# A change to a kernel

A Trainium2 kernel in Tile. Each change is traced through the code before it is run; then its result is given, and at the end why.

## The inputs

From the reference program:

~~~python
D_MODEL = 1024
BATCH = 1
SEQ = 1024
DEPTH = 1
DEC_BATCH = 1
DEC_SEQ = 32
PAST_LEN = 512
CHUNK = 64
D_MIX = D_MODEL
D_CONV = D_MIX // 2
D_RET = D_MIX - D_CONV
N_RET_HEADS = 4
HEAD_DIM = D_RET // N_RET_HEADS
CONV_WIDTH = 31
D_FF = 2816
ROPE_THETA = 10000.0
EPS = 1e-6
D_IN = 2 * D_CONV + 4 * D_RET
kernel_name = "hybrid_conformer_retention_stream_step"
_first_inputs = setup_inputs
_narrow_inputs = setup_inputs
~~~

The reference program's inputs, by name, type and shape:

~~~text
x_prompt: float32 [1, 1024, 1024]
x_sample: float32 [1, 32, 1024]
state_conv: float32 [1, 1, 30, 512]
state_ret: float32 [1, 1, 4, 128, 128]
ffn1_norm_pre: float32 [1, 1024]
ffn1_w_gate: float32 [1, 1024, 2816]
ffn1_w_up: float32 [1, 1024, 2816]
ffn1_w_down: float32 [1, 2816, 1024]
ffn1_norm_post: float32 [1, 1024]
mix_norm_pre: float32 [1, 1024]
w_in: float32 [1, 1024, 3072]
conv_w: float32 [1, 31, 512]
conv_b: float32 [1, 512]
conv_ln_g: float32 [1, 512]
conv_ln_b: float32 [1, 512]
ret_gn_g: float32 [1, 512]
w_out: float32 [1, 1024, 1024]
mix_norm_post: float32 [1, 1024]
ffn2_norm_pre: float32 [1, 1024]
ffn2_w_gate: float32 [1, 1024, 2816]
ffn2_w_up: float32 [1, 1024, 2816]
ffn2_w_down: float32 [1, 2816, 1024]
ffn2_norm_post: float32 [1, 1024]
~~~

## The kernel

This version passes the check below.

~~~python
import heapq
from contextlib import ExitStack
import numpy as np
import concourse.bass as bass
import concourse.tile as tile
from concourse import mybir
from concourse._compat import with_exitstack
F32 = mybir.dt.float32
F32R = mybir.dt.float32r
AF = mybir.ActivationFunctionType
ALU = mybir.AluOpType
P = 128
D = 1024
KD = D // P
FF = 2816
NF = FF // P
NP = NF // 2
TS = 32
TP = 1024
T = TS + TP
PAST = 512
Q = 264
HT = 2 * Q
GAP = 30
NCV = 4
CW = 31
H = 4
EPS = 1e-6
GAMMA = [1.0 - 2.0 ** (-5 - h) for h in range(H)]
NG, GW = 6, 88
RCH = [[(0, TS), (32, 124), (156, 124), (280, 124), (404, 124)],
       [(0, 106), (106, 106), (212, 106), (318, 105), (423, 105)]]
DBLK = [(0, 1), (1, 2), (3, 2), (5, 2), (7, 4)]
VEC = {}
_o = 0
for _n, _w in (("f1pre", 8), ("f1post", 8), ("mpre", 8), ("mpost", 8), ("f2pre", 8), ("f2post", 8),
               ("cw", NCV * CW), ("cb", NCV), ("lg", NCV), ("lb", NCV), ("gn", H), ("zc", H), ("ex", H)):
    VEC[_n] = _o
    _o += _w
NVEC = _o
WBUFS = 7
FBUFS = 4
TAP_STEP = 1.0
RET_DELAY = (6.0, 11.0, 4.0, 5.0)
SPREAD = 5.0
NORM_DELAY = (2.0, 3.0)
BEGIN_DELAY = 14.0
SPILL_STEP = (1.4, 2.8, 5.6, 9.0)
POST_STEP = 3.0
MAKE_STEP = (4.5, 9.0)
KEEP_DELAY = 5.0
NEXT_DELAY = (16.0, 3.0)
MM_US = 0.124
@with_exitstack
def layer_kernel(ctx: ExitStack, tc: tile.TileContext, a: dict, o: dict):
    nc = tc.nc
    PS = bass.MemoryType.PSUM
    cst = ctx.enter_context(tc.tile_pool(name="cst", bufs=1))
    tp = ctx.enter_context(tc.tile_pool(name="tp", bufs=8))
    wp = ctx.enter_context(tc.tile_pool(name="wp", bufs=WBUFS))
    fp = ctx.enter_context(tc.tile_pool(name="fp", bufs=FBUFS))
    sml = ctx.enter_context(tc.tile_pool(name="sml", bufs=2))
    psm = ctx.enter_context(tc.tile_pool(name="psm", bufs=1, space=PS))
    pss = ctx.enter_context(tc.tile_pool(name="pss", bufs=2, space=PS))
    drm = ctx.enter_context(tc.tile_pool(name="drm", bufs=1, space=bass.MemoryType.DRAM))
    vec = cst.tile([P, NVEC], F32, name="vec")
    idn = cst.tile([P, P], F32, name="idn")
    one = cst.tile([P, P], F32, name="one")
    msk = cst.tile([P, P], F32, name="msk")
    mhalf = cst.tile([P, 8], F32, name="mhalf")
    uid = [0]
    def nm(s):
        uid[0] += 1
        return f"{s}_{uid[0]}"
    now = [0.0]
    pend = []
    def at(t, fn):
        uid[0] += 1
        heapq.heappush(pend, (t, uid[0], fn))
    def later(dt, fn):
        at(now[0] + dt, fn)
    def advance(dt):
        now[0] += dt
        while pend and pend[0][0] <= now[0]:
            heapq.heappop(pend)[2]()
    def held(ins):
        if last_mm:
            tc.add_manual_dep(ins.ins, last_mm[0], mybir.DependencyInfo(
                mybir.DependencyClass.NoSync, mybir.DependencyReason.SCHED_ONLY), reason="load")
    def load(out, in_):
        held(nc.sync.dma_start(out=out, in_=in_))
    last_mm = []
    def step():
        t, _, fn = heapq.heappop(pend)
        now[0] = max(now[0], t)
        fn()
    def flush():
        while pend:
            step()
    def col(name, i):
        return vec[:, VEC[name] + i:VEC[name] + i + 1]
    def ftile(s):
        return fp.tile([P, 8, Q], F32, name=nm(s), tag="f")
    def gtile(s):
        return fp.tile([P, 8, Q], F32, name=nm(s), tag="g", bufs=2)
    def flat(x):
        return x.rearrange("p s c -> p (s c)")
    def stt(n, s, tag="st"):
        return pss.tile([P, 512], F32, name=nm(s), tag=tag)[:, :n]
    def split(x, n, dve):
        hi = wp.tile([P, 4 * P], F32R, name=nm("whi"), tag="wh")[:, :n]
        lo = wp.tile([P, 4 * P], F32R, name=nm("wlo"), tag="wl")[:, :n]
        nc.scalar.activation(hi, x[:, :n], AF.Copy)
        (nc.vector if dve else nc.gpsimd).tensor_tensor(lo, x[:, :n], hi, ALU.subtract)
        return hi, lo
    def raw():
        return wp.tile([P, 4 * P], F32, name=nm("raw"), tag="raw", bufs=5)
    def fetch(t, src, i, nk):
        nc.sync.dma_start(out=t.rearrange("p (k c) -> p k c", k=nk), in_=src[:, i])
    def prep(src, nk, kind, dve_lo, late):
        ws = []
        def seven():
            n = nk * P
            w, keep = src if isinstance(src, tuple) else (src, None)
            a11, a12, a21, a22, s2 = (raw()[:, :n] for _ in range(5))
            for t, i in ((a11, 0), (a21, 1), (a22, 2), (a12, 3)):
                fetch(t, w, i, nk)
            yield
            s1 = wp.tile([P, 4 * P], F32, name=nm("s1"), tag="s1", bufs=1)[:, :n]
            v = nc.vector
            v.tensor_tensor(s1, a21, a22, ALU.add)
            v.tensor_tensor(s2, s1, a11, ALU.subtract)
            v.tensor_tensor(a21, a11, a21, ALU.subtract)
            yield
            for p, x in enumerate((a11, s1, a12, s2, a12, a22, a21)):
                if p == 4:
                    v.tensor_tensor(a12, a12, s2, ALU.subtract)
                if keep and p in (0, 2, 5):
                    pair = []
                    for from_, t in zip(keep, ("wh", "wl")):
                        y = wp.tile([P, 4 * P], F32R, name=nm("w" + t), tag=t)
                        load(y.bitcast(F32), from_[:, (0, None, 1, None, None, 3)[p]])
                        pair.append(y)
                    ws.append(tuple(pair))
                else:
                    ws.append(split(x, n, p in dve_lo))
                yield
        def packed():
            n = nk * P
            per = 4 // nk
            r = [raw() for _ in range((6 + per) // per)]
            a11, s1, a12, s2, s4, a22, s3 = (r[p // per][:, p % per * n:p % per * n + n] for p in range(7))
            for t, i in ((a11, 0), (s3, 1), (a22, 2), (a12, 3)):
                fetch(t, src, i, nk)
            yield
            v = nc.vector
            v.tensor_tensor(s1, s3, a22, ALU.add)
            v.tensor_tensor(s2, s1, a11, ALU.subtract)
            v.tensor_tensor(s4, a12, s2, ALU.subtract)
            v.tensor_tensor(s3, a11, s3, ALU.subtract)
            yield
            for p, x in enumerate(r):
                m = min(per, 7 - p * per) * n
                hi, lo = split(x, m, p in dve_lo)
                ws.extend((hi[:, o:o + n], lo[:, o:o + n]) for o in range(0, m, n))
                yield
        def plain():
            n = nk * P
            w, kept = src if isinstance(src, tuple) else (src, ())
            t = []
            def get():
                t.append(raw()[:, :n])
                fetch(t[-1], w, (0, 3, 1, 2)[len(t) - 1], nk)
            for p in range(3 if late else 4):
                get()
            yield
            yield
            for p in range(4):
                if len(t) == p:
                    get()
                pair = split(t[p], n, p in dve_lo)
                ws.append(pair)
                for to, x in zip(kept, pair):
                    later(KEEP_DELAY, lambda to=to, x=x, p=p: nc.sync.dma_start(out=to[:, p], in_=x.bitcast(F32)))
                yield
        def ready_made():
            for p in range(4):
                tags = ("wh", "wl") if p < 3 else ("raw", "raw")
                pair = []
                for x, t in zip(src, tags):
                    w = wp.tile([P, 4 * P], F32R, name=nm("w" + t), tag=t, **({"bufs": 5} if t == "raw" else {}))
                    load(w.bitcast(F32), x[:, p])
                    pair.append(w)
                ws.append(tuple(pair))
            yield
        return ws, {"seven": seven, "packed": packed, "plain": plain, "made": ready_made}[kind]()
    made_w, to_make = {}, []
    def kept(name):
        made_w[name] = tuple(drm.tile([P, 4, 4 * P], F32, name=nm("wm")) for _ in range(2))
        return made_w[name]
    def make_later(name, src):
        hi, lo = kept(name)
        to_make.extend((src, hi, lo, q) for q in (0, 1))
    def unit_once(name, src, visit):
        if name in made_w:
            unit(made_w[name], 4, [visit], kind="made")
        else:
            unit((src, kept(name)), 4, [visit], kind="plain")
    def make_weights(dt):
        if to_make:
            later(dt, lambda x=to_make.pop(0): make_pair(*x))
    def make_pair(src, hi, lo, q):
        n = 4 * P
        g = flat(fp.tile([P, 8, Q], F32R, name=nm("mk"), tag="g", bufs=2))
        x, h = g[:, 0:2 * n], g[:, 2 * n:4 * n]
        for i, b in enumerate(((0, 3), (1, 2))[q]):
            load(x[:, i * n:(i + 1) * n].bitcast(F32).rearrange("p (k c) -> p k c", k=4), src[:, b])
        def split2():
            nc.scalar.activation(h, x.bitcast(F32), AF.Copy)
            nc.gpsimd.tensor_tensor(x, x.bitcast(F32), h, ALU.subtract)
        def store():
            for to, v in ((hi, h), (lo, x)):
                nc.sync.dma_start(out=to[:, 2 * q:2 * q + 2], in_=v.bitcast(F32).rearrange("p (a c) -> p a c", a=2))
        later(MAKE_STEP[0], split2)
        later(MAKE_STEP[1], store)
    PART = ((0, 0), (1, 0), (0, 1), (1, 1), (0, 2), (1, 3), (1, 2))
    def differences(b, d):
        v = nc.vector
        v.tensor_tensor(d[:, 0], b[:, 3], b[:, 0], ALU.subtract)
        v.tensor_tensor(d[:, 1], b[:, 2], d[:, 0], ALU.subtract)
        v.tensor_tensor(d[:, 2], b[:, 2], b[:, 3], ALU.subtract)
        v.tensor_tensor(d[:, 3], b[:, 1], d[:, 1], ALU.subtract)
    def ttiles():
        return [tp.tile([P, n, Q], F32R, name=nm(t), tag=t) for t, n in (("tah", 3), ("tal", 3), ("tbh", 4), ("tbl", 4))]
    def seven(t):
        return [(t[2 * a][:, i], t[2 * a + 1][:, i]) for a, i in PART]
    def tbuild(b, d, dst, j, kp):
        t = ttiles()
        nc.scalar.activation(t[0], b[:, 0:3], AF.Copy)
        nc.vector.tensor_tensor(t[1], b[:, 0:3], t[0], ALU.subtract)
        def rest():
            differences(b, d)
            nc.scalar.activation(t[2], d, AF.Copy)
            nc.vector.tensor_tensor(t[3], d, t[2], ALU.subtract)
            dst[j][kp] = seven(t)
        return t, rest
    def tplain(b, dst, j, kp):
        hi = tp.tile([P, 4, Q], F32R, name=nm("tbh"), tag="tbh")
        lo = tp.tile([P, 4, Q], F32R, name=nm("tbl"), tag="tbl")
        nc.scalar.activation(hi, b, AF.Copy)
        nc.vector.tensor_tensor(lo, b, hi, ALU.subtract)
        dst[j][kp] = four(hi, lo)
    def four(hi, lo):
        return [(hi[:, i], lo[:, i]) for i in (0, 3, 1, 2)]
    def pieces(f):
        return f[:, 0:4:3], f[:, 1:3]
    def bank(s, bufs):
        return psm.tile([P, 512], F32, name=nm(s), tag=s, bufs=bufs)[:, :Q]
    def ready(tj, nk):
        while len(tj) < nk or None in [tj.get(k) for k in range(nk)]:
            step()
    def visit_plain(ws, tj, nk, evict, after, between, early=False):
        blocks = [(m, s) for m in (0, 1) for s in (0, 1)]
        def part(m, s, k, ps):
            w = slice(k * P, (k + 1) * P)
            for i in (0, 1):
                (wh, wl), (xh, xl) = ws[2 * m + i], tj[k][2 * i + s]
                for n, (l, r) in enumerate(((wh, xh), (wh, xl), (wl, xh))):
                    mm = nc.tensor.matmul(ps, l[:, w], r, start=k == 0 and i == 0 and n == 0,
                                          stop=k == nk - 1 and i == 1 and n == 2)
            last_mm[:] = [mm.ins.name]
            advance(6 * MM_US)
        def out(m, s):
            return bank(*(("px", 2) if s == 0 else ("py", 1) if m else ("pz", 1)))
        if early:
            ps = {}
            for k in range(nk):
                while k not in tj:
                    step()
                for b in blocks:
                    if k == 0:
                        ps[b] = out(*b)
                    part(*b, k, ps[b])
                between()
            for b in blocks:
                evict(*b, ps[b])
        else:
            ready(tj, nk)
            for b in blocks:
                ps = out(*b)
                for k in range(nk):
                    part(*b, k, ps)
                between()
                evict(*b, ps)
        after()
    def visit(ws, tj, nk, dst, acc, after, between):
        ready(tj, nk)
        def first(to, ps):
            if acc:
                nc.vector.tensor_tensor(to, to, ps, ALU.add)
            else:
                nc.scalar.activation(to, ps, AF.Copy)
        def add(to, ps):
            nc.vector.tensor_tensor(to, to, ps, ALU.add)
        def product(p, ps, start):
            for k in range(nk):
                w = slice(k * P, (k + 1) * P)
                (wh, wl), (xh, xl) = ws[p], tj[k][p]
                for i, (l, r) in enumerate(((wh, xh), (wh, xl), (wl, xh))):
                    mm = nc.tensor.matmul(ps, l[:, w], r, start=start and k == 0 and i == 0,
                                          stop=k == nk - 1 and i == 2, skip_group_check=True)
                last_mm[:] = [mm.ins.name]
                advance(3 * MM_US)
            between()
        x = bank("px", 2)
        product(0, x, True)
        first(dst[0], x)
        z = bank("pz", 1)
        product(1, z, True)
        first(dst[3], z)
        y = bank("py", 1)
        product(2, y, True)
        add(dst[0], y)
        product(3, x, False)
        first(dst[1], x)
        product(4, z, False)
        add(dst[1], z)
        y = bank("py", 1)
        product(5, y, True)
        first(dst[2], y)
        product(6, x, False)
        add(dst[3], x)
        add(dst[2], x)
        after()
    program = []
    def unit(src, nk, visits, dve_lo=(), kind="seven"):
        program.append((src, nk, visits, dve_lo, kind))
    trickle = []
    def run(opening):
        made = [prep(s, nk, kind, dl, n > 0 and program[n - 1][4] == "made") for n, (s, nk, _, dl, kind) in enumerate(program)]
        made.append(([], iter(())))
        next(made[0][1])
        opening()
        for _ in made[0][1]:
            pass
        next(made[1][1])
        for n, (src, nk, visits, _, kind) in enumerate(program):
            ws = made[n][0]
            nxt = made[n + 1][1]
            each = 4 if kind in ("plain", "made") else 7
            total = each * len(visits)
            if n + 1 < len(program):
                nkind = program[n + 1][4]
                pieces_ = {"seven": 7, "packed": (7 * program[n + 1][1] + 3) // 4, "plain": 4, "made": 1}[nkind]
                if nkind == kind == "seven":
                    plan = [max(0, total - 8 - (total > 7) * 3)] + [total - 7 + i for i in range(7)]
                else:
                    plan = [0] + [total - 1 - (pieces_ - 1 - i) * max(1, min(2, (total - 1) // pieces_)) for i in range(pieces_)]
            else:
                plan = []
            count = [0]
            def between():
                i = count[0]
                count[0] += 1
                for _ in range(plan.count(i)):
                    next(nxt, None)
                while trickle and trickle[0][0] <= now[0]:
                    trickle.pop(0)[1]()
            for before, tj, dst, acc, after in visits:
                if before:
                    before()
                if kind in ("plain", "made"):
                    visit_plain(ws, tj, nk, dst, after, between, acc)
                else:
                    visit(ws, tj, nk, dst(), acc, after, between)
            for _ in nxt:
                pass
            if n + 2 < len(program):
                next(made[n + 2][1])
            made[n] = None
    class Norm:
        def __init__(self, n, hold=False):
            self.n, self.got, self.hold = n, 0, hold
        def add(self, x, dt=0.0, sq=None):
            def first(sq=sq):
                if sq is None:
                    sq = fp.tile([P, 4, Q], F32, name=nm("sq"), tag="sq", bufs=1)
                nc.scalar.activation(sq, x, AF.Square)
                a, b = sq[:, 0:4:2], sq[:, 1:4:2]
                if self.got:
                    nc.vector.tensor_tensor(self.ss, self.ss, a, ALU.add)
                    nc.vector.tensor_tensor(self.ss, self.ss, b, ALU.add)
                else:
                    self.ss = fp.tile([P, 2, Q], F32, name=nm("ss"), tag="ss", bufs=2)
                    nc.vector.tensor_tensor(self.ss, a, b, ALU.add)
                self.got += 1
            if dt:
                later(dt, first)
            else:
                first()
        def finish(self, inv, mul, done, dt=NORM_DELAY):
            def first():
                assert self.got == self.n
                sp = stt(8, "sp")
                for g in range(NG):
                    s, c = divmod(g * GW, Q)
                    mm = nc.tensor.matmul(sp[:GW, g:g + 1], self.ss[:, s, c:c + GW], one[:, 0:1], start=True, stop=True)
                    if self.hold:
                        held(mm)
                v = sml.tile([P, 8], F32, name=nm("v"), tag="v")[:GW, :NG]
                r = sml.tile([P, 8], F32, name=nm("r"), tag="r")
                nc.vector.tensor_scalar(v, sp[:GW, :NG], inv / mul ** 2, EPS / mul ** 2, ALU.mult, ALU.add)
                nc.gpsimd.tensor_tensor(r[:GW, :NG], v, mhalf[:GW, :NG], ALU.pow)
                def second():
                    rb = self.ss
                    for s in range(2):
                        bc = stt(Q, "bc", "op")
                        for c in range(Q // GW):
                            g = s * (Q // GW) + c
                            nc.tensor.matmul(bc[:, c * GW:(c + 1) * GW], r[:GW, g:g + 1].to_broadcast([GW, P]), idn[:GW, :GW],
                                             start=True, stop=True)
                        nc.scalar.activation(rb[:, s], bc, AF.Copy)
                    done(rb)
                later(dt[1], second)
            later(dt[0], first)
    def half(j):
        return slice(j * HT, (j + 1) * HT)
    def two(x):
        return x.rearrange("p (s c) -> p s c", s=2)
    def groups(fs):
        return [f[:, 4 * i:4 * i + 4] for f in fs for i in (0, 1)]
    def pre_norm(j, bs, nrm, g, dst, also=None, plain=False, dt=NORM_DELAY, then=lambda: None, slow=False, keep=None):
        def done(rb):
            if keep is not None:
                keep["rb"] = rb
                later(0.1, lambda: go(rb))
            else:
                go(rb)
        def go(rb):
            if also is not None:
                ex = [tp.tile([P, 4, Q], F32R, name=nm("ex"), tag=t) for t in ("tbh", "tbl")]
            rest = []
            def scaled(kp, b):
                for i, x in enumerate(pieces(b)):
                    nc.vector.scalar_tensor_tensor(x, x, col(g, 2 * kp + i), rb, ALU.mult, ALU.mult)
                if plain:
                    tplain(b, dst, j, kp)
            for kp, b in enumerate(bs):
                if slow:
                    later(SPREAD * kp, lambda kp=kp, b=b: scaled(kp, b))
                    continue
                scaled(kp, b)
                if plain:
                    continue
                if kp % 2 == 0:
                    d = gtile("df")
                t, r = tbuild(b, d[:, 4 * (kp % 2):4 * (kp % 2) + 4], dst, j, kp)
                if also is not None:
                    hi, lo = (x[:, kp] for x in ex)
                    nc.scalar.activation(hi, b[:, 3], AF.Copy)
                    nc.vector.tensor_tensor(lo, b[:, 3], hi, ALU.subtract)
                    r11, r21, r22 = ((t[0][:, i], t[1][:, i]) for i in range(3))
                    also[j][kp] = [r11, (hi, lo), r21, r22]
                    rest.append(r)
                else:
                    r()
            for i, r in enumerate(rest):
                if keep is not None:
                    later(11.0 + 3.0 * i, r)
                else:
                    r()
            then()
        nrm.finish(1.0 / D, 1.0, done, dt)
    def residual(j, res):
        xs = []
        for k in range(KD):
            t = "tah" if k % 2 else "tal"
            xs.append(tp.tile([P, 3, Q], F32, name=nm("xs"), tag=t)[:, 0:2])
            load(flat(xs[k]), res[k, :, half(j)])
        return xs
    def post_norm(j, fs, nrm, xs, g, mul, out, gpre, dst, also=None, plain=False, slow=False):
        def done(rb):
            n2 = Norm(4)
            def pair(kp, b):
                for k, y in zip((2 * kp, 2 * kp + 1), pieces(b)):
                    nc.vector.scalar_tensor_tensor(y, y, col(g, k), rb, ALU.mult, ALU.mult)
                    nc.vector.tensor_tensor(y, y, xs[k], ALU.add)
                    nc.sync.dma_start(out=two(out[k, :, half(j)]), in_=y)
                if gpre is not None:
                    n2.add(b, 1.5 if slow else 2.5)
            for kp, b in enumerate(groups(fs)):
                if slow or gpre is not None:
                    later((SPREAD if slow else 2.5) * kp, lambda kp=kp, b=b: pair(kp, b))
                else:
                    pair(kp, b)
            if gpre is not None:
                pre_norm(j, groups(fs), n2, gpre, dst, also if j == 0 else None, plain,
                         (4 * SPREAD, 4.0) if slow else NEXT_DELAY, slow=slow)
        nrm.finish(1.0 / D, mul, done, (4.0, 4.0) if slow else NORM_DELAY)
    def ffn(xt, wgu, wdn, res, gpost, out, gpre, nxt, lead, first, key):
        hth = drm.tile([NP, 2, P, 7, Q], F32, name=nm("hth"))
        htl = drm.tile([NP, 2, P, 7, Q], F32, name=nm("htl"))
        hb = {}
        def up_unit(fp_, j):
            def gate_dst():
                f = hb[fp_, j] = ftile("h")
                return [f[:, i] for i in (0, 3, 1, 2)]
            def gate_after():
                f = hb[fp_, j]
                nc.scalar.activation(f[:, 0:4], f[:, 0:4], AF.Silu)
            def up_dst():
                f = hb[fp_, j]
                return [f[:, i] for i in (4, 7, 5, 6)]
            def up_after():
                f = hb[fp_, j]
                nc.vector.tensor_tensor(f[:, 0:4], f[:, 0:4], f[:, 4:8], ALU.mult)
                spill()
            def spill():
                f = hb.pop((fp_, j))
                raw4 = fp_ >= DBLK[-1][0]
                hi = fp.tile([P, 8, Q], F32R, name=nm("hh"), tag="g", bufs=2)
                lo = fp.tile([P, 8, Q], F32R, name=nm("hl"), tag="g", bufs=2)
                def part(a, b, o):
                    nc.scalar.activation(hi[:, a:b], f[:, a + o:b + o], AF.Copy)
                    nc.vector.tensor_tensor(lo[:, a:b], f[:, a + o:b + o], hi[:, a:b], ALU.subtract)
                def store():
                    n = 4 if raw4 else 7
                    nc.sync.dma_start(out=hth[fp_, j, :, :n], in_=hi[:, :n].bitcast(F32))
                    nc.sync.dma_start(out=htl[fp_, j, :, :n], in_=lo[:, :n].bitcast(F32))
                if raw4:
                    later(SPILL_STEP[0], lambda: part(0, 4, 0))
                    later(SPILL_STEP[2], store)
                    return
                later(SPILL_STEP[0], lambda: part(0, 3, 0))
                later(SPILL_STEP[1], lambda: differences(f[:, 0:4], f[:, 4:8]))
                later(SPILL_STEP[2], lambda: part(3, 7, 1))
                later(SPILL_STEP[3], store)
            def place(m, s):
                return hb[fp_, j][:, ((0, 3), (1, 2))[m][s]]
            def gate_before():
                hb[fp_, j] = ftile("h")
            raw_x = key == 1 and fp_ == 0
            def gate_evict(m, s, ps):
                if raw_x:
                    while "rb" not in un:
                        step()
                    nc.vector.tensor_tensor(place(m, s), ps, un["rb"][:, s], ALU.mult)
                    ps = place(m, s)
                nc.scalar.activation(place(m, s), ps, AF.Silu)
            def up_evict(m, s, ps):
                if raw_x:
                    nc.vector.tensor_tensor(place(m, s), place(m, s), un["rb"][:, s], ALU.mult)
                nc.vector.tensor_tensor(place(m, s), place(m, s), ps, ALU.mult)
            if j == 0 and fp_ < lead:
                x = un if raw_x else first[j]
                return (gate_before, x, gate_evict, fp_ == 0, lambda: None), (None, x, up_evict, False, spill)
            return (None, xt[j], gate_dst, False, gate_after), (None, xt[j], up_dst, False, up_after)
        for j in (0, 1):
            for f in range(lead):
                for i in (0, 1):
                    if j == 0:
                        unit_once((key, f, i), wgu[f, i], up_unit(f, j)[i])
                    else:
                        unit((wgu[f, i], made_w[key, f, i]), 4, [up_unit(f, j)[i]], (4,))
        for f in range(lead, NP):
            vs = [up_unit(f, j) for j in (0, 1)]
            for i in (0, 1):
                v0, v1 = vs[0][i], vs[1][i]
                if f == NP - 1 and i == 1:
                    v1 = (lambda: build(0, 2, 8.0, 0.0), *v1[1:])
                unit(wgu[f, i], 4, [v0, v1])
        ys = [[], []]
        sums = [None, None]
        xs = [None, None]
        def alloc():
            for j in (0, 1):
                ys[j] += [ftile("ys"), ftile("ys")]
        hts = [[{}, {}] for _ in DBLK]
        def load_t(b, j, k):
            kp = DBLK[b][0] + k
            if b == len(DBLK) - 1:
                t = [tp.tile([P, 4, Q], F32R, name=nm(x), tag=x) for x in ("tbh", "tbl")]
                hts[b][j][k] = four(*t)
                parts = [(t[0], hth, slice(0, 4)), (t[1], htl, slice(0, 4))]
            else:
                t = ttiles()
                hts[b][j][k] = seven(t)
                parts = list(zip(t, (hth, htl, hth, htl), (slice(0, 3), slice(0, 3), slice(3, 7), slice(3, 7))))
            return [lambda x=x, n=n, src=src: load(x.bitcast(F32), src[kp, j, :, n]) for x, src, n in parts]
        def build(b, free, us, wait):
            nk = DBLK[b][1]
            todo = [(j, k) for j in (0, 1) for k in range(nk)]
            n = min(free, len(todo))
            for i, (j, k) in enumerate(todo):
                t = now[0] + (us / n * i if i < n else wait)
                parts = 2 if b == len(DBLK) - 1 else 4
                for q in range(parts):
                    def one(q=q, j=j, k=k):
                        if q == 0:
                            got[b, j, k] = load_t(b, j, k)
                        got[b, j, k][q]()
                    trickle.append((t + (us / n / parts * q if i < n else 0.0), one))
        got = {}
        for b, (k0, nk) in enumerate(DBLK):
            last = b == len(DBLK) - 1
            def dn_visit(m, j, before, b=b, last=last):
                def block(i, s):
                    return ys[j][m // 2][:, 4 * (m % 2) + ((0, 3), (1, 2))[i][s]]
                def dst():
                    return [block(i, s) for i in (0, 1) for s in (0, 1)]
                def evict(i, s, ps):
                    nc.vector.tensor_tensor(block(i, s), block(i, s), ps, ALU.add)
                def after():
                    if last:
                        if m == 0:
                            sums[j] = Norm(4)
                            xs[j] = residual(j, res)
                        sums[j].add(ys[j][m // 2][:, 4 * (m % 2):4 * (m % 2) + 4])
                        if m == 3:
                            post_norm(j, ys[j], sums[j], xs[j], gpost, 0.5, out, gpre, nxt, None, True, j == 1 and gpre is not None)
                return (before, hts[b][j], evict if last else dst, not last and b > 0, after)
            def start(b=b, nk=nk):
                if b == 0:
                    alloc()
                if b + 1 < len(DBLK):
                    us = 21 * nk * MM_US
                    build(b + 1, 8 - 2 * nk, max(5 * us, 16.0), 7 * us)
            def make_first():
                for i in range(len(to_make) if key == 1 else 0):
                    make_weights(1.0 + 7.5 * i)
            src = [wdn[m, :, :, k0:k0 + nk] for m in range(4)]
            if last:
                for j in (0, 1):
                    for m in range(4):
                        unit(src[m], nk, [dn_visit(m, j, make_first if m == j == 0 else None)], (), "plain")
            else:
                for m in range(4):
                    unit(src[m], nk, [dn_visit(m, j, start if m == j == 0 else None) for j in (0, 1)], (), "packed")
    def mixer(xt, wt):
        cd = drm.tile([NCV, P, T], F32, name="cd")
        rd = drm.tile([H, P, T], F32, name="rd")
        sd = drm.tile([H, P, P], F32, name="sd")
        cf = {}
        hf = {}
        U0 = 4 * Q
        S = {}
        turn = {}
        def conv_unit(i, j):
            nu = HT + (CW - 1) * (2 - j)
            def before():
                f = cf[i, j] = ftile("cu")
                u = flat(f)[:, U0:U0 + nu]
                if j == 0:
                    load(u[:, 0:CW - 1], a["sconv"][:, i, :])
                    held(nc.gpsimd.memset(u[:, CW - 1 + TS:2 * (CW - 1) + TS], 0.0))
                else:
                    nc.gpsimd.tensor_copy(u[:, 0:CW - 1], cf[i])
            def evict(m, s, ps):
                f = cf[i, j]
                u = flat(f)[:, U0:U0 + nu]
                if m == 0:
                    nc.scalar.activation(f[:, s], ps, AF.Sigmoid)
                else:
                    o0 = (CW - 1) * (2 - j) + s * Q
                    c0 = TS if j == s == 0 else 0
                    nc.vector.tensor_tensor(u[:, o0 + c0:o0 + Q], f[:, s, c0:], ps[:, c0:], ALU.mult)
                    if c0:
                        nc.vector.tensor_tensor(u[:, CW - 1:CW - 1 + TS], f[:, s, :TS], ps[:, :TS], ALU.mult)
            def after():
                f = cf[i, j]
                x = flat(f)
                u = x[:, U0:U0 + nu]
                if j == 0:
                    nc.sync.dma_start(out=o["convs"][:, i, :], in_=u[:, TS:TS + CW - 1])
                    tl = sml.tile([P, CW - 1], F32, name=nm("tl"), tag=f"tl{i}", bufs=1)
                    nc.gpsimd.tensor_copy(tl, u[:, nu - (CW - 1):])
                    cf[i] = tl
                else:
                    nc.sync.dma_start(out=o["convp"][:, i, :], in_=u[:, nu - (CW - 1):])
                m = nu - (CW - 1)
                cc = x[:, 0:m]
                w = VEC["cw"] + i * CW
                taps.append((i, j, u, cc, m, w, 0))
                if len(taps) == 1:
                    at(now[0], lambda: tap(now[0]))
            return (before, xt[j], evict, False, after)
        taps = []
        def tap(t0):
            i, j, u, cc, m, w, t = taps[0]
            if t == 0:
                nc.vector.tensor_scalar(cc, u[:, 0:m], vec[:, w:w + 1], col("cb", i), ALU.mult, ALU.add)
            else:
                nc.vector.scalar_tensor_tensor(cc, u[:, t:t + m], vec[:, w + t:w + t + 1], cc, ALU.mult, ALU.add)
            if t + 1 < CW:
                taps[0] = (i, j, u, cc, m, w, t + 1)
            else:
                taps.pop(0)
                cf.pop((i, j))
                if j == 0:
                    nc.sync.dma_start(out=cd[i, :, 0:TS], in_=cc[:, 0:TS])
                    nc.sync.dma_start(out=cd[i, :, TS:HT], in_=cc[:, TS + GAP:])
                else:
                    nc.sync.dma_start(out=cd[i, :, half(1)], in_=cc)
                done.add(("c", i, j))
                go_on(j)
            if taps:
                at(t0 + TAP_STEP, lambda: tap(t0 + TAP_STEP))
        done = set()
        def go_on(j):
            if ("x", j) not in done:
                return
            if all(("c", i, j) in done for i in range(NCV)) and ("cn", j) not in done:
                done.add(("cn", j))
                jobs.append(lambda: conv_norm(j))
            if all(("r", h, j) in done for h in range(H)) and ("rb", j) not in done:
                done.add(("rb", j))
                jobs.append(lambda: ret_build(j))
            next_job()
        jobs, busy = [], []
        def next_job():
            if jobs and not busy:
                busy.append(1)
                later(0.5, jobs.pop(0))
        def job_done():
            busy.clear()
            next_job()
        def conv_norm(j):
            f = gtile("cn")
            bs = groups([f])
            cs = [x for b in bs for x in pieces(b)]
            for i in range(NCV):
                load(cs[i], two(cd[i, :, half(j)]))
            s = fp.tile([P, 2, Q], F32, name=nm("cs"), tag="ss", bufs=2)
            for i in range(1, NCV):
                nc.vector.tensor_tensor(s, s if i > 1 else cs[0], cs[i], ALU.add)
            def mean():
                for b in range(2):
                    mb = stt(Q, "mb", "op")
                    nc.tensor.matmul(mb, one, s[:, b], start=True, stop=True)
                    for i in range(NCV):
                        nc.vector.scalar_tensor_tensor(cs[i][:, b], mb, -1.0 / (NCV * P), cs[i][:, b], ALU.mult, ALU.add)
                n2 = Norm(2)
                n2.add(bs[0], 3.0)
                n2.add(bs[1], 4.5)
                n2.finish(1.0 / (NCV * P), 1.0, scale, (7.0, 3.0))
            def scale(rb):
                for i in range(NCV):
                    nc.vector.tensor_tensor(cs[i], cs[i], rb, ALU.mult)
                    nc.scalar.activation(cs[i], cs[i], AF.Silu, scale=col("lg", i), bias=col("lb", i))
                    if i % 2:
                        tplain(bs[i // 2], wt, j, i // 2)
                job_done()
            later(5.0, mean)
        def ret_build(j):
            f = gtile("rf")
            for h in range(H):
                load(pieces(f[:, 4 * (h // 2):4 * (h // 2) + 4])[h % 2], two(rd[h, :, half(j)]))
            for i in (0, 1):
                tplain(f[:, 4 * i:4 * i + 4], wt, j, 2 + i)
            job_done()
        def head_unit(h, j):
            def qk_before():
                hf[h, j] = ftile("hd")
                if h == 0:
                    for x, t in (("cos", "tah"), ("sin", "tal")):
                        hf[x] = tp.tile([P, 3, Q], F32, name=nm(x), tag=t)[:, 0:2]
                        load(hf[x], two(a[x][:, half(j)]))
                hf["sw"] = [tp.tile([P, 3, Q], F32, name=nm("sw"), tag=t)[:, 0:2] for t in ("tah", "tal")]
            def qk_evict(m, s, ps):
                sw = hf["sw"][m][:, s]
                nc.scalar.activation(sw[0:64], ps[64:128], AF.Copy)
                nc.scalar.activation(sw[64:128], ps[0:64], AF.Copy)
                nc.vector.tensor_tensor(hf[h, j][:, 2 * m + s], ps, hf["cos"][:, s], ALU.mult)
            def qk_after():
                f = hf[h, j]
                for m, sw in enumerate(hf["sw"]):
                    t = f[:, 2 * m:2 * m + 2]
                    nc.vector.tensor_tensor(sw, sw, hf["sin"], ALU.mult)
                    nc.vector.tensor_tensor(t, t, sw, ALU.add)
            def vg_evict(m, s, ps):
                nc.scalar.activation(hf[h, j][:, 4 + 2 * m + s], ps, AF.Silu if m else AF.Copy)
            def vg_after():
                f = hf[h, j]
                t = {x: flat(f[:, 2 * i:2 * i + 2]) for i, x in enumerate("qkvg")}
                for c, (r0, L) in enumerate(RCH[j]):
                    retain(h, j, c, r0, L, t)
            return (qk_before, xt[j], qk_evict, False, qk_after), (None, xt[j], vg_evict, False, vg_after)
        def retain(h, j, c, r0, L, t):
            smp = j == 0 and c == 0
            rt = RET_DELAY
            q, k, v = (t[x][:, r0:r0 + L] for x in "qkv")
            def first():
                kvs = stt(3 * P, "kvs")
                kp, vp, sp = kvs[:, 0:P], kvs[:, P:2 * P], kvs[:, 2 * P:2 * P + L]
                nc.tensor.transpose(kp[:L], k, idn)
                nc.tensor.transpose(vp[:L], v, idn)
                nc.tensor.matmul(sp[:L], k, q, start=True, stop=True)
                kt = sml.tile([P, P], F32, name=nm("kt"), tag="kt")
                nc.scalar.activation(kt[:L], kp[:L], AF.Copy, scale=float(GAMMA[h] ** L))
                vt = sml.tile([P, P], F32, name=nm("vt"), tag="vt")
                nc.scalar.activation(vt[:L], vp[:L], AF.Copy, scale=vec[:L, VEC["zc"] + h:VEC["zc"] + h + 1])
                sm = sml.tile([P, P], F32, name=nm("sm"), tag="sm")
                nc.vector.tensor_tensor(sm[:L, :L], sp[:L], msk[:L, :L], ALU.mult)
                later(rt[0], lambda: second(kt, vt, sm))
            def second(kt, vt, sm):
                if smp:
                    R = sml.tile([P, P], F32, name=nm("st0"), tag="S", bufs=3)
                    load(R, a["sret"][:, h, :])
                elif j == 1 and c == 0:
                    R = sml.tile([P, P], F32, name=nm("st1"), tag="S", bufs=3)
                    load(R, sd[h])
                else:
                    R = S.get(h)
                uo = stt(2 * P, "uo", "op")
                up, op = uo[:, 0:P], uo[:, P:2 * P]
                nc.tensor.matmul(up, kt[:L], vt[:L], start=True, stop=True)
                nc.tensor.matmul(op[:L], sm[:L, :L], vt[:L], start=True, stop=R is None)
                if R is not None:
                    nc.tensor.matmul(op[:L], q, R, start=False, stop=True)
                Sn = sml.tile([P, P], F32, name=nm("S"), tag="S", bufs=3)
                if R is None:
                    nc.scalar.activation(Sn, up, AF.Copy)
                else:
                    nc.vector.scalar_tensor_tensor(Sn, R, float(GAMMA[h] ** L), up, ALU.mult, ALU.add)
                if smp:
                    nc.sync.dma_start(out=o["rets"][:, h, :], in_=Sn)
                else:
                    S[h] = Sn
                    if r0 + L == HT:
                        nc.sync.dma_start(out=o["retp"][:, h, :] if j else sd[h], in_=Sn)
                bs = sml.tile([P, 6], F32, name=nm("bs"), tag="bs")
                mv = sml.tile([P, 2], F32, name=nm("mv"), tag="mv")
                nc.vector.bn_stats(bs[:L], op[:L])
                nc.vector.bn_aggr(mv[:L], bs[:L])
                rs = sml.tile([P, 2], F32, name=nm("rs"), tag="rs")
                nc.vector.tensor_scalar(rs[:L, 0:1], mv[:L, 1:2], vec[:L, VEC["ex"] + h:VEC["ex"] + h + 1], None, ALU.add)
                nc.gpsimd.tensor_tensor(rs[:L, 1:2], rs[:L, 0:1], mhalf[:L, 0:1], ALU.pow)
                on = sml.tile([P, P], F32, name=nm("on"), tag="on")
                nc.vector.tensor_scalar(on[:L], op[:L], mv[:L, 0:1], rs[:L, 1:2], ALU.subtract, ALU.mult)
                later(rt[1], lambda: third(on))
            def third(on):
                rp = stt(L, "rp")
                nc.tensor.transpose(rp, on[:L], idn[:L, :L])
                r = t["g"][:, r0:r0 + L]
                nc.vector.scalar_tensor_tensor(r, rp, col("gn", h), r, ALU.mult, ALU.mult)
                if c == len(RCH[j]) - 1:
                    nc.sync.dma_start(out=rd[h, :, half(j)], in_=t["g"])
                    hf.pop((h, j))
                    done.add(("r", h, j))
                    go_on(j)
            at = max(now[0] + rt[2], turn.get(h, 0.0))
            turn[h] = at + rt[3]
            later(at - now[0], first)
        def free(j):
            done.add(("x", j))
            go_on(j)
        return conv_unit, head_unit, free
    def out_proj(wt, res, gpost, out, gpre, nxt, also):
        ys = [[], []]
        sums = [None, None]
        xs = []
        def o_visit(m, j):
            def before():
                if m % 2 == 0:
                    ys[j].append(ftile("ys"))
                if m == j == 0:
                    to_make.extend(to_make2)
                    for i in range(len(to_make)):
                        make_weights(20.0 + 7.0 * i)
            def evict(i, s, ps):
                nc.scalar.activation(ys[j][m // 2][:, 4 * (m % 2) + ((0, 3), (1, 2))[i][s]], ps, AF.Copy)
            def after():
                if m == 0:
                    sums[j] = Norm(4)
                    if j == 0:
                        xs[:] = [residual(0, res), residual(1, res)]
                sums[j].add(ys[j][m // 2][:, 4 * (m % 2):4 * (m % 2) + 4])
                if m == 3:
                    post_norm(j, ys[j], sums[j], xs[j], gpost, 1.0, out, gpre, nxt, also)
            return (before, wt[j], evict, False, after)
        for j in (0, 1):
            for m in range(4):
                unit_once(("wo", m), a["wo"][m], o_visit(m, j))
    x1 = drm.tile([KD, P, T], F32, name="x1")
    x2 = drm.tile([KD, P, T], F32, name="x2")
    xt = [[{}, {}] for _ in range(4)]
    nc.sync.dma_start(out=vec, in_=a["vec"])
    nc.vector.memset(one, 1.0)
    nc.vector.memset(mhalf, -0.5)
    first = [[{}, {}], [{}, {}]]
    un = {}
    def fetch_x(j, q):
        f = ftile("x")
        for k in range(4):
            to = pieces(f[:, 4 * (k // 2):4 * (k // 2) + 4])[k % 2]
            nc.sync.dma_start(out=to, in_=two(a["x"][4 * q + k, :, half(j)]))
        return f
    inp = [None, None]
    def opening():
        inp[0] = [fetch_x(0, q) for q in (0, 1)]
        nc.sync.dma_start(out=idn, in_=a["idn"])
        at(0.0, lambda: begin(0))
        at(0.0, others)
    def others():
        inp[1] = [fetch_x(1, q) for q in (0, 1)]
        nc.sync.dma_start(out=msk, in_=a["msk"])
    def begin(j):
        bs = groups(inp[j])
        nrm = Norm(4, j == 1)
        if j == 0:
            sq = [gtile("sq"), gtile("sq")]
        for i, b in enumerate(bs):
            if j == 0:
                hi = tp.tile([P, 4, Q], F32R, name=nm("uh"), tag="tbh")
                lo = tp.tile([P, 4, Q], F32R, name=nm("ul"), tag="tbl")
                for n, (x, h, l) in enumerate(zip(pieces(b), pieces(hi), pieces(lo))):
                    g = col("f1pre", 2 * i + n)
                    nc.scalar.activation(h, x, AF.Copy, scale=g)
                    nc.vector.scalar_tensor_tensor(l, x, g, h, ALU.mult, ALU.subtract)
                un[i] = four(hi, lo)
            nrm.add(b, 0.0 if j == 0 else 2.0 * i, sq[i // 2][:, 4 * (i % 2):4 * (i % 2) + 4] if j == 0 else None)
        pre_norm(j, bs, nrm, "f1pre", xt[0], first[0] if j == 0 else None, False, (9.5, 2.0) if j == 0 else (12.0, 4.0),
                 (lambda: later(BEGIN_DELAY, lambda: begin(1))) if j == 0 else lambda: None, keep=un if j == 0 else None)
    win = a["win"]
    for x in "h0 c0 c1 h1".split():
        i = int(x[1])
        for u in (i,) if x[0] == "c" else (4 + 2 * i, 5 + 2 * i):
            make_later(("win", u), win[u])
    ffn(xt[0], a["wgu1"], a["wd1"], a["x"], "f1post", x1, "mpre", xt[1], 3, first[0], 1)
    to_make2 = []
    for f in (0, 1):
        for i in (0, 1):
            x = kept((2, f, i))
            to_make2.extend((a["wgu2"][f, i], *x, q) for q in (0, 1))
    conv, head, free = mixer(xt[1], xt[2])
    def cu(i, j):
        unit_once(("win", i), win[i], conv(i, j))
    def hu(h, j):
        for i, v in enumerate(head(h, j)):
            unit_once(("win", 4 + 2 * h + i), win[4 + 2 * h + i], v)
    for j in (0, 1):
        for x in ("h0", "c0", "c1", "h1", "c2", "h2", "c3", "h3") if j == 0 else ("c0", "c1", "h0", "c2", "h1", "c3", "h2", "h3"):
            (cu if x[0] == "c" else hu)(int(x[1]), j)
        src, nk, ((b, tj, dst, acc, after),), dl, pl = program[-1]
        def then(after=after, j=j):
            after()
            free(j)
        program[-1] = (src, nk, [(b, tj, dst, acc, then)], dl, pl)
    out_proj(xt[2], x1, "mpost", x2, "f2pre", xt[3], first[1])
    ffn(xt[3], a["wgu2"], a["wd2"], x2, "f2post", o["y"], None, None, 3, first[1], 2)
    run(opening)
    flush()
def constants():
    half = P // 2
    pos = np.concatenate([np.arange(PAST, PAST + TS), np.arange(TP)]).astype(np.float32)
    inv = (np.float64(10000.0) ** (-np.arange(half) / half)).astype(np.float32)
    ang = (pos[None, :] * inv[:, None]).astype(np.float32).astype(np.float64)
    cos, sin = np.cos(ang), np.sin(ang)
    s = P ** -0.5
    g = np.array(GAMMA)
    i = np.arange(P)
    msk = i[None, :] >= i[:, None]
    zc = s * g[None, :] ** (-(i[:, None] + 1.0))
    ex = EPS * g[None, :] ** (-2.0 * (i[:, None] + 1.0))
    f = lambda v: np.ascontiguousarray(v, dtype=np.float32)
    return dict(
        cos=f(np.concatenate([cos, cos])), sin=f(np.concatenate([-sin, sin])),
        msk=f(msk), idn=f(np.eye(P)),
    ), f(np.concatenate([zc, ex], axis=1))
def kernel(**inputs):
    import concourse.bacc as bacc
    from concourse.bass_utils import run_bass_kernel_spmd
    w = {k: np.asarray(v) for k, v in inputs.items()}
    def blocks(m, pairs):
        t = m.reshape(m.shape[0] // P, P, m.shape[1] // P, P)
        return np.ascontiguousarray(np.stack([
            np.stack([t[0::2, :, c1], t[0::2, :, c2], t[1::2, :, c2], t[1::2, :, c1]], axis=0).transpose(2, 0, 1, 3)
            for c1, c2 in pairs]))
    def cols(v):
        return v.reshape(-1, P).T
    arrays, tails = constants()
    x = np.concatenate([w["x_sample"][0], w["x_prompt"][0]], axis=0)
    arrays["x"] = np.ascontiguousarray(x.T).reshape(KD, P, T)
    even = lambda n: [(2 * i, 2 * i + 1) for i in range(n // 2)]
    for i in ("1", "2"):
        arrays["wgu" + i] = np.stack([blocks(w[f"ffn{i}_w_gate"][0], even(NF)), blocks(w[f"ffn{i}_w_up"][0], even(NF))], axis=1)
        arrays["wd" + i] = blocks(w[f"ffn{i}_w_down"][0], even(KD))
    arrays["win"] = blocks(w["w_in"][0], [(4 + i, i) for i in range(NCV)] + [p for h in range(H) for p in ((8 + h, 12 + h), (16 + h, 20 + h))])
    arrays["wo"] = blocks(w["w_out"][0], even(KD))
    arrays["sconv"] = np.ascontiguousarray(w["state_conv"][0, 0].T.reshape(NCV, P, CW - 1).transpose(1, 0, 2))
    arrays["sret"] = np.ascontiguousarray(w["state_ret"][0, 0].transpose(1, 0, 2))
    arrays["vec"] = np.ascontiguousarray(np.concatenate(
        [cols(w[n][0]) for n in ("ffn1_norm_pre", "ffn1_norm_post", "mix_norm_pre", "mix_norm_post", "ffn2_norm_pre", "ffn2_norm_post")]
        + [w["conv_w"][0].T.reshape(NCV, P, CW).transpose(1, 0, 2).reshape(P, NCV * CW)]
        + [cols(w[n][0]) for n in ("conv_b", "conv_ln_g", "conv_ln_b", "ret_gn_g")] + [tails], axis=1))
    nc = bacc.Bacc("TRN2", target_bir_lowering=False, num_devices=1, dynamic_dma_scratch_size=1024)
    ins = {k: nc.dram_tensor("in_" + k, v.shape, mybir.dt.from_np(v.dtype), kind="ExternalInput").ap() for k, v in arrays.items()}
    shapes = {"y": (KD, P, T), "convp": (P, NCV, CW - 1), "convs": (P, NCV, CW - 1), "retp": (P, H, P), "rets": (P, H, P)}
    outs = {k: nc.dram_tensor("out_" + k, s, F32, kind="ExternalOutput").ap() for k, s in shapes.items()}
    with tile.TileContext(nc, schedule_with_timeline_sim=True) as tc:
        layer_kernel(tc, ins, outs)
    r = run_bass_kernel_spmd(nc, [{"in_" + k: v for k, v in arrays.items()}], core_ids=[0]).results[0]
    y = r["out_y"].reshape(D, T).T
    conv = lambda v: v.transpose(2, 1, 0).reshape(1, 1, CW - 1, NCV * P)
    ret = lambda v: v.transpose(1, 0, 2)[None, None]
    return (np.ascontiguousarray(y[None, TS:]), np.ascontiguousarray(y[None, :TS]), conv(r["out_convp"]), ret(r["out_retp"]),
            conv(r["out_convs"]), ret(r["out_rets"]))
~~~

## The check

Each version is built for the chip and then run in the instruction-level simulator with its race detector on. The run must end, and the outputs must be finite and agree with the reference within bounds. A version can fail by a data race, a semaphore race, a deadlock, NaN or inf, wrong values, a read of memory that it has not written, or a refusal by the build. The simulator fills memory that was never written with NaN and refuses most reads of bytes that still belong to an earlier tile. Tile gives a tile its slot at its first write; tiles of one tag take their slots in the order in which the code first writes them, while other ready work may be reordered; a deadlock over slots is found when the kernel is built. The race detector takes semaphore waits and drains, with what follows from them, as order. Queue order serves between TensorE's matmuls and transposes, except in the row-tile case below; on another engine it does not order a compute instruction's write after an earlier compute instruction's read, whatever the distance. It also counts as data races, when nothing orders them, two engines on one PSUM bank and 32-partition quadrant, reads included; two matmuls from different row tiles of one tiling mode into one bank and quadrant; and two Pool instructions in which different Q7 cores both read or both write the same 16 partitions, the cores being counted from each operand's start partition. A wait on an engine's compute instruction covers its earlier compute instructions. Most reads of SBUF or PSUM bytes last written under another tensor's name are refused, padding included.

## Change 1, to the kernel above

~~~diff
--- before.py
+++ after.py
@@ -83,9 +83,9 @@
         now[0] += dt
         while pend and pend[0][0] <= now[0]:
             heapq.heappop(pend)[2]()
-    def held(ins):
-        if last_mm:
-            tc.add_manual_dep(ins.ins, last_mm[0], mybir.DependencyInfo(
+    def held(ins, after=None):
+        if after or last_mm:
+            tc.add_manual_dep(ins.ins, after or last_mm[0], mybir.DependencyInfo(
                 mybir.DependencyClass.NoSync, mybir.DependencyReason.SCHED_ONLY), reason="load")
     def load(out, in_):
         held(nc.sync.dma_start(out=out, in_=in_))
@@ -442,7 +442,9 @@
             rest = []
             def scaled(kp, b):
                 for i, x in enumerate(pieces(b)):
-                    nc.vector.scalar_tensor_tensor(x, x, col(g, 2 * kp + i), rb, ALU.mult, ALU.mult)
+                    ins = nc.vector.scalar_tensor_tensor(x, x, col(g, 2 * kp + i), rb, ALU.mult, ALU.mult)
+                    if keep is not None:
+                        held(ins, keep["evicted"])
                 if plain:
                     tplain(b, dst, j, kp)
             for kp, b in enumerate(bs):
@@ -544,7 +546,7 @@
                 if raw_x:
                     while "rb" not in un:
                         step()
-                    nc.vector.tensor_tensor(place(m, s), ps, un["rb"][:, s], ALU.mult)
+                    un["evicted"] = nc.vector.tensor_tensor(place(m, s), ps, un["rb"][:, s], ALU.mult).ins.name
                     ps = place(m, s)
                 nc.scalar.activation(place(m, s), ps, AF.Silu)
             def up_evict(m, s, ps):
~~~

### Trace

1. The hunks.
- Hunk 1: `held` gains `after`; the NoSync, SCHED_ONLY edge goes to `after or last_mm[0]`.
- Hunk 2: in `scaled`, the in-place VectorE scaling of `x` (tag "f" tiles of `inp[0]`) gets an edge to `keep["evicted"]` when `keep` is set.
- Hunk 3: `gate_evict` stores the name of its VectorE multiply (PSUM px/pz/py into `hb`, tag "f") in `un["evicted"]`.
No instruction, shape, tile or semaphore is added or removed.

2. Existing callers. `load`, the memset and `Norm.finish` call `held(ins)` with `after=None`, which reduces to the old condition. `.ins.name` is taken as in `last_mm[:] = [mm.ins.name]`, so `after` has the same type.

3. Who has `keep`? Only `begin(0)`, through `keep=un if j == 0 else None`. `done` sets `keep["rb"] = rb` and queues `later(0.1, lambda: go(rb))`. `go` calls `scaled(kp, b)` at once, because `slow` is False. Is `un["evicted"]` set before `go` runs? Otherwise the build raises a KeyError. The trace clock decides this.

4. Clock of unit 0 (key 1, f 0, gate, kind "plain", `early` = `fp_ == 0` = True).
- `opening` queues `begin(0)` and `others` at 0.0.
- `while k not in tj: step()` pops `begin(0)` at now = 0. It fills `un[0..3]`, and `finish` queues `first` at 9.5 from dt (9.5, 2.0).
- The first `advance` pops `others`.
- 4 k × 4 blocks × 6 × 0.124 = 11.904. Each part advances 0.744.
- `first` fires after part 13, at now = 9.672, and queues `second` at 11.672.
- After part 15 now = 11.16. After part 16 now = 11.904, so `second` fires, `done` sets "rb", and `go` is queued at 12.004.
- The `advance` loop stops, since 12.004 > 11.904; the pending KEEP_DELAY stores (due at 5.0) are already gone.

5. Evictions of unit 0. `between()` only advances the prep generator and the empty `trickle`; it does not pop `pend`. In `for b in blocks: evict(*b, ps[b])`, "rb" is present, so `step()` is not called. Four multiplies are traced, for (0,0), (0,1), (1,0), (1,1), and `un["evicted"]` ends as the (1,1) one. `after` is `lambda: None`.

6. Unit 1 (up, `early` False). `ready(un, 4)`: `len(un)` is now 6 and keys 0..3 are set, so no step is taken. The first part advances to 12.648 and pops `go`. The key exists, which closes step 3's question. The extra string key affects only `len(tj) < nk`, already satisfied; `un` is otherwise read by integer k or "rb".

7. Can the new edges close a cycle? Eight `scalar_tensor_tensor` instructions (4 groups × 2 pieces) must now follow evict (1,1) on VectorE. What that evict needs:
- its matmuls on py, which read `un[k]` and the unit 0 weights, all traced before `go`;
- `rb`, written by `nc.scalar.activation(rb[:, s], bc, AF.Copy)` in `second`, which rests on `sp` (tag "st") and `bc` (tag "op", bufs 2);
- a slot for `hb[0,0]` in tag "f".
Every data producer is traced before `go`, so the edge points backward in trace order, and none of them reads the scaled `x`.

8. Slots. Tag "f", FBUFS = 4: `inp[0]` takes 2 tiles and `gate_before` creates `hb[0,0]`. `others` is traced before the evictions, so both `inp[1]` tiles are written first in code. That makes `inp[0]` ×2 and `inp[1]` ×2 four tiles, and `hb[0,0]`, first written by the (0,0) evict, the fifth. Tiles of one tag are first written in code order, and a tile gets its slot at that first write. So `hb[0,0]` needs a release.

9. Who releases?
- `inp[0]` tiles are freed after their last accessors: `scaled` (in-place write), `tbuild`, the `also` splits of `b[:, 3]`, and the `rest` differences. All of these are traced in or after `go`.
- Before the change, `scaled` needed only `rb` and the `un` reads, so the scheduler could run it ahead of the evictions. The differences are ordinary ready work. `inp[0]` was freed and `hb` took the slot.
- After the change, `scaled` on both `inp[0]` tiles waits for evict (1,1), which writes `hb[0,0]`, which waits for a slot. `inp[0]` cannot be freed.

10. Can `inp[1]` free a slot instead? Its accessors include `scaled` and `tbuild` of `begin(1)`, which need that norm's `rb`.
- `Norm(4, True)` holds its matmuls behind `last_mm`. `begin(1)` is due at 12.648 + 14 = 26.648 and traced near 26.8, and `first` 12 later, near 39, inside unit 3.
- TensorE work of units 1–3 needs px/py/pz slots. Unit 0 holds px ×2, pz and py until its evictions run.
- So those matmuls never issue, `rb` for j = 1 never exists, and `inp[1]` stays live.
The cycle is evict → "f" slot → release of `inp[0]` → `scaled` → evict, with the `inp[1]` exit blocked as well.

11. Weighing. There is no KeyError, no new operand, no space growth and no removed wait. The slot cycle of steps 8–10 holds on every schedule, and a deadlock over slots is found when the kernel is built. The forecast is a deadlock reported at build.

Verdict before the run: it deadlocks (chance of passing: 7 in 100).

### Result

The version deadlocked.

~~~text
DeadlockException: Deadlock detected!
Tile px_135_409 (needed by I-410, InstMatmult from kernel.py::269) is waiting for a slot of tag 'px' of pool 'psm' (bufs=2); all of that tag's slots are held by px_102_233, px_106_258.
Tile pz_165_486 (needed by I-487, InstMatmult from kernel.py::269) is waiting for a slot of tag 'pz' of pool 'psm' (bufs=1); all of that tag's slots are held by pz_105_251.
Tile py_175_552 (needed by I-553, InstMatmult from kernel.py::269) is waiting for a slot of tag 'py' of pool 'psm' (bufs=1); all of that tag's slots are held by py_107_265.
Tile h_89_194 (needed by I-393, InstTensorTensor from kernel.py::549) is waiting for a slot of tag 'f' of pool 'fp' (bufs=4); all of that tag's slots are held by x_103_240, x_104_245, x_65_159, x_66_164.
Tile whi_176_585 (needed by I-587, InstActivation from kernel.py::113) is waiting for a slot of tag 'wh' of pool 'wp' (bufs=7); all of that tag's slots are held by whi_108_272, whi_112_308, whi_116_338, whi_127_389, whi_161_480, whi_166_513, whi_171_546.
Tile raw_220_774 (needed by I-775, InstDMACopy from kernel.py::119) is waiting for a slot of tag 'raw' of pool 'wp' (bufs=5); all of that tag's slots are held by raw_134_407, raw_186_593, raw_187_595, raw_188_597, raw_189_599.
If the tiles on a line above must be live at the same time, raise bufs= for their tag or give some of them another tag.
  line 1002, in kernel: with tile.TileContext(nc, schedule_with_timeline_sim=True) as tc:
~~~

## Trying a fix

Steps 8 to 10 found it: `h_89_194`, needed by I-393 at line 549, lacks an "f" slot; `x_65_159`, `x_66_164` are `inp[0]`, `x_103_240`, `x_104_245` are `inp[1]`. Fetching `inp[1]` after the evictions gives `hb[0,0]` the third of four slots and keeps the new edge.

~~~diff
--- before.py
+++ after.py
@@ -903,5 +903,5 @@
         nc.sync.dma_start(out=idn, in_=a["idn"])
         at(0.0, lambda: begin(0))
-        at(0.0, others)
+        at(12.0, others)
     def others():
         inp[1] = [fetch_x(1, q) for q in (0, 1)]
~~~

`others` now fires in unit 1's first advance, after the evictions at 11.904 and before `begin(1)` near 26.8. `hb[0,0]` finds a free slot. The second `inp[1]` tile waits for the first `inp[0]` tile, and `hb[1,0]` for the second, whose last difference needs a "tbh" slot freed by unit 1's matmuls. Those no longer wait on scaling. SBUF totals stay unchanged. The remaining risk is an unforeseen slot cycle from the later loads. Chance of passing: 86 in 100.

The patched version passed the check.

The pass confirms that the f-tag order was the deadlock's cause; the patched version was not run on a chip. The forecast misnamed one wait: the last difference on the second `inp[0]` tile writes `d`, of tag "g", and needs no "tbh" slot. That second `df` tile is first written after the two spill tiles of `hb[0,0]`, so with two "g" slots it waits for a store of that spill, and through it for unit 1's matmuls. `hb[1,0]` need not wait for that `inp[0]` tile, since it can also take the slot that `hb[0,0]` frees. The patch cures the fault and keeps every line of the change. It gives up the early fetch of both `inp[1]` tiles, and `msk` moves with them. Four slots hold both `inp[0]` tiles, `hb[0,0]` and one more, so delaying only `fetch_x(1, 1)` is another place to mend, not run.

## Why change 1 failed

The rule comes from the check: a tile gets its slot at its first write, and one tag's tiles are first written in code order. A tile frees its slot only after its last accessor. The passing kernel had the same five tiles, but `scaled` needed only `rb` and earlier reads of `x`, so the first `inp[0]` tile could finish and free its slot before any eviction.

On a chip. The build stops while the instructions are being ordered, so no program exists and nothing reaches a chip.

The trace in hindsight. Steps 8 to 10 decided it, and the message confirms the holders they name. Step 4's clock values 9.672, 11.672, 11.904 and 12.004 recount, as does step 6's 12.648. They also carry the repair: 12.0 falls after unit 0's evictions and before `go`, so the patched version traces the second pair of fetches between the two. The result settles step 3's doubt: no KeyError arose. Step 9 is too wide where it says that `inp[0]` was freed and `hb` took the slot: only its first tile could be freed before the evictions, because the differences on the second need a "g" slot that comes from the spill of `hb[0,0]`. One slot was enough, so the verdict stands.

To carry over. When a change adds a manual ordering edge that puts instruction A behind instruction B, list the tiles that B, or anything B waits on, writes first, and count the live tiles of their tags against `bufs`. If a tag is full and A is an accessor of one of its holders, or an accessor waits on A, the build deadlocks unless another holder can be freed independently. Moving a later-needed tile's first write behind B's can free the slot.
